# A change to a kernel

A Trainium2 kernel in raw Bass. Each change is traced through the code before it is run; then its result is given, and at the end why.

## The inputs

From the reference program:

~~~python
D_MODEL = 1024
BATCH = 1
SEQ = 128
DEPTH = 2
DEC_BATCH = 1
DEC_SEQ = 512
PAST_LEN = 128
GRID_W = 64
ROPE_THETA = 10000.0
EPS = 1e-6
Q_BLOCK = 128
N_BRANCH = 4
BRANCH_W = D_MODEL // 4
GDN_HEADS = 4
GDN_DK = BRANCH_W // GDN_HEADS
GDN_DV = BRANCH_W // GDN_HEADS
GDN_CHUNK = 64
CONV_K = 5
DIFF_HEADS = 4
DIFF_DV = BRANCH_W // DIFF_HEADS
DIFF_DQK = DIFF_DV // 2
SGU_GROUPS = 4
SGU_DIM = BRANCH_W // SGU_GROUPS
SPATIAL_CHUNK = 128
GQA_HEADS = 4
GQA_KV_HEADS = 2
GQA_DH = BRANCH_W // GQA_HEADS
N_GROUPS = 4
EXPERTS_PER_GROUP = 4
N_EXPERTS = N_GROUPS * EXPERTS_PER_GROUP
TOP_K_INNER = 2
D_EXPERT = D_MODEL // 4
IN_COLS = sum(IN_WIDTHS)
kernel_name = 'hybrid_diffusion_prefix_trunk'
~~~

The reference program's inputs, by name, type and shape:

~~~text
x_prompt: float32 [1, 128, 1024]
x_sample: float32 [1, 512, 1024]
state_gdn: float32 [1, 2, 2, 4, 64, 64]
cache_diff_k: float32 [1, 2, 128, 4, 64]
cache_diff_v: float32 [1, 2, 128, 4, 64]
cache_gqa_k: float32 [1, 2, 128, 2, 64]
cache_gqa_v: float32 [1, 2, 128, 2, 64]
c: float32 [1, 1024]
c_ctx: float32 [1024]
ada_w: float32 [2, 1024, 6144]
ada_b: float32 [2, 6144]
norm1: float32 [2, 1024]
norm2: float32 [2, 1024]
w_in: float32 [2, 1024, 6928]
gdn_conv: float32 [2, 5, 768]
gdn_a_log: float32 [2, 2, 4]
gdn_dt_bias: float32 [2, 2, 4]
gdn_norm: float32 [2, 64]
diff_lambda: float32 [2, 4, 32]
diff_norm: float32 [2, 64]
sgu_norm: float32 [2, 256]
sgu_ws: float32 [2, 4, 128, 128]
sgu_b: float32 [2, 4, 128]
gqa_qnorm: float32 [2, 64]
gqa_knorm: float32 [2, 64]
w_branch: float32 [2, 4, 256, 1024]
w_out: float32 [2, 1024, 1024]
moe_wg: float32 [2, 1024, 4]
moe_bg: float32 [2, 4]
moe_we: float32 [2, 1024, 16]
moe_be: float32 [2, 16]
moe_w1: float32 [2, 16, 1024, 256]
moe_w3: float32 [2, 16, 1024, 256]
moe_w2: float32 [2, 16, 256, 1024]
final_norm: float32 [1024]
~~~

## The kernel

This version passes the check below. Parts that the changes do not touch are left out, as marked.

~~~python
import itertools
import math
from contextlib import ExitStack
import numpy as np
import concourse.bass as bass
from concourse import mybir
F32 = mybir.dt.float32
I32 = mybir.dt.int32
ALU = mybir.AluOpType
ACT = mybir.ActivationFunctionType
AX = mybir.AxisListType
P = 128
D = 1024
KD = D // P
DEPTH = 2
CTX, LAT = 128, 512
T = CTX + LAT
NT = T // P
EPS = 1e-6
GRID_W = 64
H = 4
DK = 64
NQKV = 6
CONV = 5
CONV_IN = CTX + LAT + 4 * (CONV // 2)
CONV_OUT = CONV_IN - 2 * (CONV // 2)
# ... lines 27 to 31 left out
HS = 64
HU = 36
MT = HU // 2
NS = 6
VISITS = HU // NS
PASSES = NS // 2
# ... lines 38 to 44 left out
def constants():
# ... lines 46 to 48 left out
    parts, at, where = [], 0, {}
# ... lines 50 to 71 left out
    row, col = (tok // GRID_W).astype(np.float32), (tok % GRID_W).astype(np.float32)
# ... lines 73 to 75 left out
        ar, ac = row[:, None] * inv[None, :], col[:, None] * inv[None, :]
# ... lines 77 to 82 left out
    put("units", np.tile(HS * np.arange(HU + 1), (P, 1)))
    put("row", np.tile(np.arange(HS), (P, 1)))
# ... lines 85 to 91 left out
    ids = (np.arange(NT)[None, :] * P + i[:, None]).astype(np.int32)
    return np.ascontiguousarray(np.concatenate(parts, 1)), where, layer, ids
XT = 0
MODB = XT + KD * T
PTOK = MODB + 4 * D
MERGED = PTOK
OT = PTOK + NT * D
QPRE = PTOK + NT * TOK_COLS
OALL = QPRE + NQKV * CONV_IN
RING = OALL + NT * D
RING_WORDS = 12288
TMP = RING + RING_WORDS
ARENA = max(TMP + 2048, NS * 6144 + 6400)
class Own:
    def __init__(self, eng, sem):
        self.eng, self.sem, self.n = eng, sem, {}
    def tell(self, ins, sem):
        self.n[sem.name] = self.n.get(sem.name, 0) + 1
        ins.then_inc(sem, 1)
        self.eng.wait_ge(sem, self.n[sem.name])
    def link(self, ins):
        self.tell(ins, self.sem)
    def send(self, ins, sem):
        self.n[sem.name] = self.n.get(sem.name, 0) + 1
        ins.then_inc(sem, 1)
    def settle(self, sem):
        self.eng.wait_ge(sem, self.n[sem.name])
def build(nc, a, outs, where):
    ctx = ExitStack()
    ds = bass.ds
    with ctx:
        def sb(name, shape, dt=F32):
            return ctx.enter_context(nc.sbuf_tensor(name, shape, dt))
        h = sb("h", [P, NT, D])
        CONST_WORDS = sum(w for _, w in where.values())
        consts = sb("consts", [P, max(CONST_WORDS, P + 3 * D)])
        cond = sb("cond", [P, KD, CT])
        arena = sb("arena", [P, ARENA])
        small = sb("small", [P, 788])
        slots = sb("slots", [P, NT * 2], I32)
        slot_cols = sb("slot_cols", [P, MT, 1], I32)
# ... lines 133 to 142 stand in the diff
        gate_rows = nc.dram_tensor("gate_rows", [4 * KD, P, T], F32).ap()
        def c_(name):
            at, w = where[name]
            return consts[:, at:at + w]
        def ar(at, *shape):
            n = int(np.prod(shape))
            v = arena[:, at:at + n]
            if len(shape) == 2:
                v = v.rearrange("p (a b) -> p a b", b=shape[1])
            elif len(shape) == 3:
                v = v.rearrange("p (a b c) -> p a b c", b=shape[1], c=shape[2])
            return v
        def sm(at, *shape):
            n = int(np.prod(shape))
            v = small[:, at:at + n]
            if len(shape) == 2:
                v = v.rearrange("p (a b) -> p a b", b=shape[1])
            elif len(shape) == 3:
                v = v.rearrange("p (a b c) -> p a b c", b=shape[1], c=shape[2])
            return v
        def bank(i, n=1):
            return psum[:, i:i + n, :].rearrange("p a b -> p (a b)")
        ident, ones = c_("ident"), c_("ones")
# ... lines 166 to 168 left out
        def sems(phase, names):
            pool, names = pools[pool_of[phase]], names.split()
            while len(pool) < len(names):
                pool.append(ctx.enter_context(nc.semaphore(f"{pool_of[phase]}{len(pool)}")))
            phase_sems[phase] = pool[:len(names)]
            return dict(zip(names, pool))
# ... lines 175 to 184 left out
        def bc(v, shape, axis):
            return v.unsqueeze(axis).broadcast_to([P, *shape])
# ... lines 187 to 190 left out
        ss, rstd = sm(4, NT), sm(10, NT)
# ... lines 192 to 194 left out
        def load_ada_rows(eng, layer, i0, n, bias, norm, gain, sem, copies=CT):
            for c in range(4):
# ... lines 197 to 200 left out
                if norm:
                    src = a[norm][ds(layer, 1), :].rearrange("a (c j) -> c (a j)", c=4)[c]
                    eng.dma_start(gain[q, :], src.partition_broadcast(copies)).then_inc(sem, 16)
# ... lines 204 to 213 left out
        def ada_row(own, done, row, b, bias, gain):
            add = nc.vector.tensor_tensor(row, psum[:, b, 0:256], bias, ALU.add)
            if gain is None:
                own.tell(add, done)
            else:
                own.link(add)
                own.tell(nc.vector.scalar_tensor_tensor(row, row, 1.0, gain, ALU.add, ALU.mult), done)
# ... lines 221 to 224 left out
        def turn_rows(rows, b):
            for i in range(2):
                for half in range(2):
                    ins = nc.tensor.transpose(psum[:, b, (2 * i + half) * P:(2 * i + half + 1) * P],
                                              rows[:, i, half * P:(half + 1) * P], ident)
            return ins
        def copy_cols(own, b, done):
            for i in range(2):
                src = psum[:, b, 2 * i * P:2 * (i + 1) * P].rearrange("p (w c s) -> p s c w", w=2, c=4)[:, 0:2]
                own.send(nc.vector.tensor_copy(mcol[:, 2 * i:2 * i + 2, :].rearrange("p s (c w) -> p s c w", c=4), src), done)
        def row_of(layer, st, at):
# ... lines 236 to 247 stand in the diff
        B = sems("att", "in_b in_ws osq oreduced ostd own_a own_v own_p sq rstd_in rstd qd_ready roped tr_ps tr_done ctx_out sc_ps "
                        "qstd mx e comb rl pt_ps pt_done o_ps o_done wt_ps wt_done vn z_ps z_done lam_e lam ssd sstd "
                        "vss")
        M = sems("merge", "lg0 lg1 lg2 h_in wo g1 wa0 wa1 wa2 wa3 own_a own_v own_p tr_ps tr_done sig up_ps prod sum "
                          "out_ps gprod w_in scaled modb aw0 aw1 aw2 aw3 rows_in mod_ps row_done stored_mod cols_ps cols h_new std ht_ps "
                          "ht_done lg_ps ht_ps2 ht_done2 gqa_in early xm stored e_in e_out e2_in e2_out assign rank_ps wrow one_hot map_ps slots w_hot wmap_ps")
# ... lines 254 to 259 stand in the diff
        rowsN, biasN, gainN = ar(OALL + 4096, 3, 256), ar(MODB, 3, 256), ar(TMP + 2048, 256)
        TW = 414
        convw, dtb, alog = sm(700, CONV, NQKV), sm(580, 8), sm(588, 8)
        tok_chunks = [(QKV_COLS + at, min(TW, TOK_COLS - at)) for at in range(0, TOK_COLS, TW)]
# ... lines 264 to 273 left out
        xa, xb = slice(CTX, CTX + HALF), slice(CTX + HALF, T)
# ... lines 275 to 320 left out
        def load_later_chunks(sp, S, layer):
# ... lines 322 to 325 left out
            for n in range(3, len(chunks)):
# ... lines 327 to 332 left out
                if m < 6:
                    sp.wait_ge(S["mod_ps"], m)
# ... lines 335 to 342 left out
            sp.wait_ge(S["xm"], NT)
            sp.wait_ge(S["h_out"], 16)
            load_gate_weights(sp, S["gate_w"], 1, layer)
            sp.wait_ge(S["row_done"], 3)
            store_ada(sp, layer, 2, 3, rowsN, S["stored_mod"])
# ... lines 348 to 355 left out
        def turn_tile(pe, S, t):
            pe.wait_ge(S["xm"], t + 1)
            if t >= 2:
# ... lines 359 to 365 stand in the diff
            def project(t, k0, k1):
                if t == 0 and k0 == 0:
                    pe.wait_ge(S["w0"], 16)
# ... lines 369 to 377 left out
            def project_chunk(n):
                w, feat, units, c0 = chunks[n][1], is_feat[n], range(units_in[n]), base_c[n]
# ... lines 380 to 423 left out
            if e:
                pe.wait_ge(S["aw"], 16 * e)
                for m in range(e):
                    ada_half(m % 2, early_slots[m], 2).then_inc(S["mod_ps"], 1)
            for t in range(turned, 1):
                turn_tile(pe, S, t)
            for t in range(NT):
# ... lines 431 to 433 left out
                if t + 1 < NT:
                    if t == 0 and e:
                        pe.wait_ge(S["row_done"], 1)
                    turn_tile(pe, S, t + 1)
                project(t, first_part, KD)
            for n in range(1, len(chunks)):
                m = n - 1 + e
                if m < 6:
                    pe.wait_ge(S["aw"], 16 * (m + 1))
                    ada_half(m % 2, slotN, m // 2).then_inc(S["mod_ps"], 1)
                project_chunk(n)
        def tile_std(own, S, t, junk):
            own.link(nc.scalar.activation(junk, h[:, t, :], ACT.Square, accum_out=ss[:, t:t + 1]))
            own.tell(nc.scalar.activation(rstd[:, t:t + 1], ss[:, t:t + 1], ACT.Sqrt, bias=eps_col, scale=1.0 / D), S["std"])
        def copy_turned(act, own, S, t, ks=range(KD)):
# ... lines 449 to 454 left out
        def copy_even(act, own, S):
# ... lines 456 to 458 left out
            for n in range(1, len(chunks)):
                c0, units = base_c[n], range(units_in[n])
                def first_products():
                    for p in units:
# ... lines 463 to 469 left out
                    first_products()
                    context(0)
                    context(1)
# ... lines 473 to 484 stand in the diff
                ins = nc.vector.tensor_scalar(xt[:, k, 0:P], bank(0, 2)[:, k * P:(k + 1) * P],
                                              mcol[:, 2, k:k + 1], mcol[:, 0, k:k + 1], ALU.mult, ALU.add)
                own.send(ins, S["own_v"] if k < KD - 1 else S["nt_v"])
        def copy_odd(v, own, S, layer):
# ... lines 489 to 491 left out
            v.wait_ge(S["rows_in"], 16 * 8)
# ... lines 493 to 498 left out
            own.link(nc.vector.tensor_tensor(xs2, xs1, x11, ALU.subtract))
            own.link(nc.vector.tensor_tensor(xs3, x11, x21, ALU.subtract))
            own.link(nc.vector.tensor_tensor(xs4, x12, xs2, ALU.subtract))
            for n in range(1, len(chunks)):
                units = range(units_in[n])
# ... lines 504 to 518 left out
                if n in (2, 4, 6)[:3 - e // 2]:
                    r = (n + e) // 2 - 1
                    v.wait_ge(S["mod_ps"], n + e)
# ... lines 522 to 548 left out
        with nc.Block() as block:
# ... lines 550 to 567 left out
            def _(pe):
                pe.wait_ge(PN["ident_in"], 16)
                pe.wait_ge(PN["cond_loaded"], 32)
                nc.tensor.transpose(psum[:, 7, 0:2 * KD], crows[0:2 * KD, :], ident[0:2 * KD, 0:2 * KD]).then_inc(PN["cin_ps"], 1)
# ... lines 572 to 601 left out
            def _(v):
# ... lines 603 to 608 left out
                v.wait_ge(PN["sig"], 1)
# ... lines 610 to 669 left out
        for l in range(DEPTH):
# ... lines 671 to 694 left out
            sig = ar(TMP, 2, CONV_OUT)
# ... lines 696 to 710 left out
            FILL_PRE = 22 * KD + 15
            FILL_K, FILL_KK, FILL_X, FILL_T, FILL_U, FILL_S, FILL_Y = 2, 3, 3, 1, 1, 2, 3
            FILL_LAST = 2
            FILL_STEP = FILL_K + FILL_KK + FILL_X + (len(LEVELS) - 1) * (FILL_T + FILL_U) + 2 * FILL_LAST + FILL_S + FILL_Y
# ... lines 715 to 743 left out
            with nc.Block() as block:
# ... lines 745 to 764 left out
                def _(pe):
# ... lines 766 to 842 left out
                    for step in range(NT):
# ... lines 844 to 897 left out
                        last = step * nl + nl - 1
# ... lines 899 to 905 left out
                        pe.wait_ge(G["xt_new"], 2 * last)
                        pe.wait_ge(G["t_done"], 2 * last + 2)
# ... lines 908 to 914 left out
                        pe.wait_ge(G["zero"], 1)
# ... lines 916 to 927 left out
                        for d, t in enumerate(tiles):
# ... lines 929 to 932 left out
                            ins.then_inc(G["y_ps"], 1)
# ... lines 934 to 947 left out
                def _(act):
# ... lines 949 to 1000 left out
                    for step in range(NT):
                        done = FILL_PRE + FILL_STEP * step + FILL_K + FILL_KK
# ... lines 1003 to 1026 left out
                        for d in range(2):
                            act.wait_ge(G["y_ps"], 2 * step + d + 1)
# ... lines 1029 to 1167 left out
                def _(g):
# ... lines 1169 to 1172 left out
                    for c in range(NQKV):
                        g.wait_ge(G["sig"], c + 1)
# ... lines 1175 to 1190 left out
                    for step in range(NT):
# ... lines 1192 to 1207 left out
                        if step < NT - 1:
                            if step >= 1:
                                g.wait_ge(G["y_ps"], 2 * step)
# ... lines 1211 to 1240 left out
            HEADS = (0, 1, 2, 3, 4, 6, 5, 7)
            units = [(t, j, u) for t in range(NT) for j in HEADS for u in range(2 if j < H else 1)]
# ... lines 1243 to 1266 left out
            with nc.Block() as block:
# ... lines 1268 to 1454 left out
                def _(v):
# ... lines 1456 to 1478 left out
                    v.wait_ge(B["rstd"], 1)
# ... lines 1480 to 1630 left out
            stile, unit, place = sm(744, NT * 2), sm(754, NT * 2), sm(764, NT * 2)
# ... lines 1632 to 1648 left out
            in_unit = ar(RING + 1024, NT * 2, HU)
            id_unit = ar(RING + 1408, NT * 2, HU)
            w_unit = ar(TMP + D, NT * 2, HU)
            slot_w, slot_ctx = sm(60, MT), sm(80, MT)
            g2l, g2d, g2s = (consts[:, P + i * D:P + (i + 1) * D] for i in range(3))
            wup = [ar(i * 4096, 4096) for i in range(NS)]
            XB = NS * 6144
# ... lines 1656 to 1658 left out
            unit_of = lambda u: (u % NS) * VISITS + u // NS
            LAST_UNIT = unit_of(HU - 2)
            column_of = lambda j: (j % PASSES) * VISITS + j // PASSES
            rows_of = lambda name: a[name].rearrange("l e (p k) n -> (l e p) (k n)", p=P)
            w1r, w3r, w2r = rows_of("moe_w1"), rows_of("moe_w3"), rows_of("moe_w2")
            def load_up(u, parts=(0, 1)):
                at = HU if u == 0 and l + 1 == DEPTH else unit_of(u)
                for i in parts:
                    rows = (w1r, w3r)[i]
                    nc.gpsimd.indirect_dma_start(
                        out=wup[u % NS][:, i * 2048:(i + 1) * 2048], out_offset=None, in_=rows,
                        in_offset=bass.IndirectOffsetOnAxis(ap=wrow[:, at, :], axis=0),
                        bounds_check=DEPTH * NE * P - 1, oob_is_err=False).then_inc(waX[u % NS], 16)
            def gather(j):
                nc.gpsimd.indirect_dma_start(
                    out=xg[:, j % 2, :], out_offset=None, in_=tok_rows,
                    in_offset=bass.IndirectOffsetOnAxis(ap=slot_cols[:, column_of(j), :], axis=0)).then_inc(gX[j % 2], 16)
# ... lines 1676 to 1680 left out
            yv = ar(XB + 4352, 2, D)
            fin = [ar(OALL + 4096 - (10 - i) * D, D) for i in range(10)]
            fjunk, fout, fgain = ar(PTOK, D), ar(PTOK + D, NT, D), ar(PTOK + 6 * D, D)
            wbX = [Q[f"wb{i}"] for i in range(NS)]
            last = l == DEPTH - 1
# ... lines 1686 to 1694 stand in the diff
            def merge_sync(sp):
                gates_stored(sp, l, GITEMS)
                sp.wait_ge(B["ctx_out"], 64)
                clear(sp, "att")
                def load_gates(i):
                    if i >= 3:
                        sp.wait_ge(M["sig"], PARTS * (i - 2))
# ... lines 1702 to 1718 left out
                def store_tokens(t):
                    sp.wait_ge(M["xm"], t + 1)
# ... lines 1721 to 1760 left out
                for t in range(NT - 1):
                    store_tokens(t)
                    if l + 1 < DEPTH and t < 2:
                        sp.wait_ge(M["mod_ps"], t + 1)
                        load_ada(2 + t)
                if l + 1 < DEPTH:
# ... lines 1767 to 1772 left out
                sp.wait_ge(M["row_done"], len(modulations))
                store_ada(sp, l, 5, 1, rowsM[:, 0:1, :], M["stored_mod"])
                sp.wait_ge(M["stored"], 16 * NT)
            def experts_sync(sp):
                sp.wait_ge(M["stored_mod"], 16 * stored_rows)
# ... lines 1778 to 1785 stand in the diff
                    sp.wait_ge(X["h_ps"], MT - 2)
                    load_ada_half(sp, l + 1, 2, 0, early_slots[0], X["aw"])
                sp.wait_ge(X["h_ps"], MT - 1)
                clear(sp, "merge")
                if last:
                    sp.dma_start(fgain, a["final_norm"].partition_broadcast(P)).then_inc(X["gain"], 16)
                else:
                    load_ada_half(sp, l + 1, 2, 1, early_slots[1], X["aw"])
                    load_chunk(sp, X, l + 1, 0)
                    load_ada_rows(sp, l + 1, 2, 3, biasN, None, None, X["rows_in"])
                if last:
                    for t in range(NT):
                        sp.wait_ge(X["done"], t + 1)
# ... lines 1799 to 1801 left out
                else:
                    sp.wait_ge(X["fused"], 1)
                    load_chunk(sp, X, l + 1, 1)
                    load_chunk(sp, X, l + 1, 2)
                    sp.wait_ge(X["fused"], NT)
                    load_later_chunks(sp, X, l + 1)
            def merge_tensor(pe):
# ... lines 1809 to 1839 left out
                def turn_h(t):
                    pe.wait_ge(M["h_new"], 2 * t + 2)
                    if t >= 1:
                        pe.wait_ge(M["ht_done"], t)
                    for k in range(KD):
                        ins = nc.tensor.transpose(bank(2, 2)[:, k * P:(k + 1) * P], h[:, t, k * P:(k + 1) * P], ident)
                    ins.then_inc(M["ht_ps"], 1)
                def turn_last(half):
                    pe.wait_ge(M["h_new"], 2 * (NT - 1) + half + 1)
                    if half == 0:
                        pe.wait_ge(M["ht_done"], NT - 1)
                    for k in range(half * KD // 2, (half + 1) * KD // 2):
                        ins = nc.tensor.transpose(bank(2, 2)[:, k * P:(k + 1) * P], h[:, NT - 1, k * P:(k + 1) * P], ident)
                    ins.then_inc(M["ht_ps"] if half == 0 else M["ht_ps2"], 1)
                def logits(t):
                    pe.wait_ge(M["ht_done"], t + 1)
# ... lines 1856 to 1867 left out
                def modulation(n):
                    j = slot_of_half[n]
                    pe.wait_ge(awM[j], 16 * (1 + slot_of_half[:n].count(j)))
                    ada_half(n % 2, slotM[j], bank_of_row[n // 2]).then_inc(M["mod_ps"], 1)
# ... lines 1872 to 1904 left out
                nc.tensor.matmul(totals, c_("before"), assign.rearrange("p t e -> p (t e)"), start=True, stop=False)
# ... lines 1906 to 1927 left out
                if l + 1 < DEPTH:
                    pe.wait_ge(M["row_done"], 3)
                    turn_rows(rowsM[:, 1:3, :], 3).then_inc(M["cols_ps"], 1)
            def experts_tensor(pe):
                def turn(j):
                    pe.wait_ge(gX[j % 2], 16 * (j // 2 + 1))
                    if j >= 1:
                        pe.wait_ge(X["xt_done"], j)
# ... lines 1936 to 1938 left out
                    ins.then_inc(X["xt_ps"], 1)
                def up_last():
                    j, u = MT - 1, HU - 2
                    pe.wait_ge(X["xt_done"], j + 1)
                    pe.wait_ge(waX[u % NS], 32 * (u // NS + 1))
                    pe.wait_ge(X["ht_done"], j - 1)
# ... lines 1945 to 1950 left out
                    ins.then_inc(X["h_ps"], 1)
                def turn_hidden_last():
                    j = MT - 1
                    pe.wait_ge(X["hdn"], j + 1)
                    nc.tensor.transpose(psum[:, 2 + j % 2, 0:P], hid[:, 0:P], ident).then_inc(X["ht_ps"], 1)
                def down_last():
                    j, u = MT - 1, HU - 2
                    pe.wait_ge(X["ht_done"], j + 1)
                    pe.wait_ge(wbX[u % NS], 16 * (u // NS + 1))
                    pe.wait_ge(X["y_v"], j - 1)
# ... lines 1961 to 1965 left out
                    ins.then_inc(X["y_ps"], 1)
                def up(j):
                    pe.wait_ge(X["xt_done"], j + 1)
# ... lines 1969 to 1971 left out
                    if j >= 2:
                        pe.wait_ge(X["ht_done"], j - 1)
# ... lines 1974 to 1979 left out
                    ins.then_inc(X["h_ps"], 1)
                def turn_hidden(j):
                    pe.wait_ge(X["hdn"], j + 1)
# ... lines 1983 to 1985 left out
                    ins.then_inc(X["ht_ps"], 1)
                def down(j):
                    pe.wait_ge(X["ht_done"], j + 1)
# ... lines 1989 to 1991 left out
                    if j >= 2:
                        pe.wait_ge(X["y_v"], j - 1)
# ... lines 1994 to 2001 left out
                    ins.then_inc(X["y_ps"], 1)
                turn(0)
                for j in range(MT + 1):
# ... lines 2005 to 2012 left out
                    elif j >= 1:
# ... lines 2014 to 2016 left out
                    elif j == MT - 1:
                        turn_hidden_last()
                def close_tile(t):
                    b, q = acc_bank[t], slice(t * P, (t + 1) * P)
                    if t == 0:
                        pe.wait_ge(X["xt_done"], MT)
                    if t == 1:
                        pe.wait_ge(X["ht_done"], MT)
                    if t == 4:
                        pe.wait_ge(X["fused"], 1)
                    if t == 2:
# ... lines 2028 to 2041 stand in the diff
                        rows = slice(c * HS, (c + 1) * HS)
# ... lines 2043 to 2051 stand in the diff
                own = Own(act, M["own_a"])
                for t in range(NT):
                    act.wait_ge(M["tr_ps"], t + 1)
                    own.tell(nc.scalar.activation(oT[:, 0:KD - 2, t * P:(t + 1) * P],
# ... lines 2056 to 2058 left out
                for i, (n, c, f, half) in enumerate(gparts):
# ... lines 2060 to 2063 left out
                    own.send(nc.scalar.activation(sg[:, i % 2, :], lgt[j % 3][:, f, half * HT:(half + 1) * HT],
                                                  ACT.Sigmoid), M["sig"])
                act.wait_ge(M["up_ps"], len(gparts))
                for t in range(NT):
                    if t == NT - 1:
                        act.wait_ge(M["ht_ps"], NT)
# ... lines 2070 to 2076 left out
                    if t < NT - 1:
                        act.wait_ge(M["ht_ps"], t + 1)
# ... lines 2079 to 2086 left out
            def experts_scalar(act):
                def evac_x(j):
                    act.wait_ge(X["xt_ps"], j + 1)
                    if j >= 2:
                        act.wait_ge(X["h_ps"], j - 1)
                    nc.scalar.activation(xgT[:, j % 2, :], bank(0, 2), ACT.Copy).then_inc(X["xt_done"], 1)
                act.wait_ge(M["row_done"], len(modulations))
# ... lines 2094 to 2096 left out
                for j in range(MT + 1):
                    if j < MT:
                        act.wait_ge(X["h_ps"], j + 1)
                        if j >= 1:
                            act.wait_ge(X["hdn"], j)
                        fw = 256 if j < MT - 1 else P
                        nc.scalar.activation(sgx[:, 0:fw], psum[:, 2 + j % 2, 0:fw], ACT.Silu).then_inc(X["sig"], 1)
# ... lines 2104 to 2106 left out
                        evac_x(j + 1)
                    if j < MT:
                        act.wait_ge(X["ht_ps"], j + 1)
                        if j >= 1:
# ... lines 2111 to 2119 stand in the diff
                        act.wait_ge(X["y_v"], j)
                        for hf in range(2):
                            if j < MT:
                                at = unit_of(2 * (j - 1) + hf) * HS
                                act.dma_start(y_dram[at:at + HS, :], yv[hf * HS:(hf + 1) * HS, (j - 1) % 2, :])\
                                   .then_inc(stX[(j - 1) % 2], 16)
                            else:
                                at = LAST_UNIT * HS
                                act.dma_start(y_dram[at:at + HS, hf * 512:(hf + 1) * 512],
                                              yv[hf * HS:(hf + 1) * HS, (j - 1) % 2, 0:512]).then_inc(stX[(j - 1) % 2], 16)
                own = Own(act, X["own_a"])
                def std_of(t):
# ... lines 2132 to 2138 stand in the diff
                        std_of(t)
                else:
                    std_of(0)
                    copy_turned(act, own, X, 0, range(KD // 2))
# ... lines 2143 to 2148 left out
            def merge_vector(v):
                own = Own(v, M["own_v"])
# ... lines 2151 to 2153 left out
                for i in range(len(gparts)):
                    v.wait_ge(M["sig"], i + 1)
# ... lines 2156 to 2164 left out
                def invert_std(t):
                    v.wait_ge(M["std"], t + 1)
# ... lines 2167 to 2231 left out
                link(vec.tensor_tensor(over, bc(counts, [16, MAXT], 2), bc(c_("units")[:, 0:MAXT], [16, MAXT], 1),
                                       ALU.is_gt))
# ... lines 2234 to 2255 left out
                    link(vec.tensor_tensor(ge, bc(stile, [NT * 2, HU + 1], 2), bc(c_("units"), [NT * 2, HU + 1], 1),
                                           ALU.is_ge))
                    link(vec.tensor_reduce(unit, ge[:, :, 1:], AX.X, ALU.add))
                    link(vec.scalar_tensor_tensor(place, unit, -float(HS), stile, ALU.mult, ALU.add))
                    link(vec.tensor_tensor(in_row, bc(place, [NT * 2, HS], 2), bc(c_("row"), [NT * 2, HS], 1), ALU.is_equal))
# ... lines 2261 to 2268 left out
                if l + 1 == DEPTH:
# ... lines 2270 to 2272 left out
                    own.tell(vec.tensor_copy(wrow[:, HU:, 0], first_up), M["wrow"])
# ... lines 2274 to 2279 left out
                for k in range(2):
                    q = slice(k * NT, (k + 1) * NT)
                    ins = vec.tensor_tensor(w_unit[:, q, :], in_unit[:, q, :], bc(wtop[:, :, k], [NT, HU], 2), ALU.mult)
                    link(ins) if k == 0 else own.tell(ins, M["w_hot"])
                v.wait_ge(M["map_ps"], 1)
                own.tell(vec.tensor_copy(slot_ids, psum[:, 1, 0:MT]), M["slots"])
# ... lines 2286 to 2299 stand in the diff
                v.wait_ge(M["rows_in"], 16 * (12 if l + 1 < DEPTH else 4))
                for r in range(len(modulations)):
                    v.wait_ge(M["mod_ps"], 2 * r + 2)
                    ada_row(own, M["row_done"], rowsM[:, r, :], bank_of_row[r], biasM[:, r, :], gainM if r == 2 else None)
                if l + 1 < DEPTH:
# ... lines 2305 to 2307 left out
            def experts_vector(v):
                vec = nc.vector
                own = Own(v, X["own_v"])
                def gate_slots(j):
                    at = column_of(j)
# ... lines 2313 to 2319 left out
                def store_y(j):
                    at = column_of(j)
                    if j == MT - 1:
                        v.wait_ge(stX[j % 2], 32 * (j // 2))
                        v.wait_ge(X["y_ps"], j + 1)
# ... lines 2325 to 2327 left out
                    v.wait_ge(X["y_ps"], j + 1)
                    if j >= 2:
                        v.wait_ge(stX[j % 2], 32 * (j // 2))
                    own.tell(vec.scalar_tensor_tensor(yv[:, j % 2, :], bank(4 + 2 * (j % 2), 2), slot_w[:, at:at + 1], g2s,
                                                      ALU.mult, ALU.mult), X["y_v"])
                for j in range(MT + 1):
                    if j < MT:
                        v.wait_ge(X["sig"], j + 1)
                        if j >= 1:
                            v.wait_ge(X["ht_ps"], j)
                        if j == MT - 1:
                            vec.tensor_tensor(hid[:, 0:P], sgx[:, 0:P], psum[:, 2 + j % 2, P:256], ALU.mult)\
                                .then_inc(X["hdn"], 1)
                        else:
                            vec.tensor_tensor(hid.rearrange("p (k q) -> p q k", k=2),
                                          sgx.rearrange("p (q k) -> p q k", k=2),
                                          psum[:, 2 + j % 2, 256:512].rearrange("p (q k) -> p q k", k=2), ALU.mult)\
                            .then_inc(X["hdn"], 1)
# ... lines 2346 to 2372 stand in the diff
                        own.tell(vec.tensor_tensor(h[:, t, :], h[:, t, :], fin[2 * t + 1], ALU.add), X["fused"])
                def final_rows(t):
                    v.wait_ge(X["std"], t + 1)
                    own.link(vec.reciprocal(rstd[:, t:t + 1], rstd[:, t:t + 1]))
                    own.tell(vec.scalar_tensor_tensor(fout[:, t, :], h[:, t, :], rstd[:, t:t + 1], fgain,
# ... lines 2378 to 2393 stand in the diff
                    elif t >= 2:
                        scale_tile(v, own, X, t - 1)
                if last:
# ... lines 2397 to 2399 left out
                if not last:
                    copy_odd(v, own, X, l + 1)
            def merge_gpsimd(g):
                own = Own(g, M["own_p"])
# ... lines 2404 to 2430 left out
                g.wait_ge(M["mod_ps"], 2)
# ... lines 2432 to 2440 left out
            def experts_gpsimd(g):
                def load_down(u):
                    if u >= NS:
                        g.wait_ge(X["y_ps"], (u - NS) // 2 + 1)
                    nc.gpsimd.indirect_dma_start(
                        out=wdn[u % NS], out_offset=None, in_=w2r,
                        in_offset=bass.IndirectOffsetOnAxis(ap=wrow[:, unit_of(u), :], axis=0),
                        bounds_check=DEPTH * NE * P - 1, oob_is_err=False).then_inc(wbX[u % NS], 16)
                g.wait_ge(M["mod_ps"], 2 * len(modulations))
                for j in range(1, MT + 1):
                    if 2 <= j < MT:
                        g.wait_ge(X["xt_ps"], j - 1)
                        gather(j)
                    for u in (2 * j, 2 * j + 1):
                        if u < HU - 1:
                            if u >= NS:
                                g.wait_ge(X["h_ps"], (u - NS) // 2 + 1)
                            if u > 2 or not last:
# ... lines 2459 to 2474 stand in the diff
                @block.sync
                def _(sp):
                    merge_sync(sp)
# ... lines 2478 to 2501 left out
def kernel(**inputs):
# ... lines 2503 to 2505 left out
    table, where, layer, ids = constants()
    arrays, args = {}, {}
    given = {name: np.ascontiguousarray(inputs[name]) for name in _INS}
    given.update(consts=table, layer_consts=layer, ids=ids)
# ... lines 2510 to 2516 left out
~~~

## The check

Each version is built for the chip and then run in the instruction-level simulator with its race detector on. The run must end, and the outputs must be finite and agree with the reference within bounds. A version can fail by a data race, a semaphore race, a deadlock, NaN or inf, wrong values, a read of memory that it has not written, or a refusal by the build. The simulator fills memory that was never written with NaN and refuses most reads of bytes that still belong to an earlier tile.

## Change 1, to the kernel above

~~~diff
--- before.py
+++ after.py
@@ -133,10 +133,11 @@
         slot_ids = slot_cols[:, :, :].rearrange("p j o -> p (j o)")
         wrow = sb("wrow", [P, HU + 1, 1], I32)
         slot_col = sb("slot_col", [P, NT * 2, 1], I32)
+        slot_first = sb("slot_first", [P, 2, 1], I32)
         psum = ctx.enter_context(nc.psum_tensor("psum", [P, 8, 512], F32))
         mod_rows = nc.dram_tensor("mod_rows", [DEPTH, 2, 6 * D], F32).ap()
         tok_rows = nc.dram_tensor("tok_rows", [T, D], F32).ap()
-        y_rows = nc.dram_tensor("y_rows", [(HU - 1) * HS, D], F32).ap()
+        y_rows = nc.dram_tensor("y_rows", [(HU - 1) * HS + 1, D], F32).ap()
         y_last = nc.dram_tensor("y_last", [(HU - 1) * HS, D], F32).ap()
         h_rows = nc.dram_tensor("h_rows", [P, NT, D], F32).ap()
         decay_dram = nc.dram_tensor("decay_rows", [2 * H, LAT], F32).ap()
@@ -236,12 +237,12 @@
             return mod_rows[ds(layer, 1), st, at:at + D].rearrange("a n -> (a n)").partition_broadcast(P)
         N_NAMES = ("h_out gate_w w0 w1 w2 own_a own_v std xm nt_ps nt_done proj_ps evac_a evac_v aw rows_in mod_ps "
                    "row_done stored_mod cx_ps cx_done pr_ps pr_a pr_v tsum nt_v conv_in consts_in ")
-        X_NAMES = "st0 st1 xt_ps xt_done h_ps sig hdn ht_ps ht_done y_ps y_v g2 fused "
+        X_NAMES = "st0 st1 xt_ps xt_done h_ps sig hdn ht_ps ht_done y_ps y_v g2 fused ids hot zero zero_out acc_ps "
         PN = sems("first", N_NAMES + "ctx_in lat_in ident_in zeroed cin_ps cond_loaded sig cond_ready aw0 aw1 aw2 aw3 rows0_in mod0_ps row0_done "
                            "cols_ps cols")
         XN = sems("next", N_NAMES + X_NAMES)
         W = {n: ctx.enter_context(nc.semaphore(n)) for n in "gl_ps gl_done gw0 gw1 gs0 gs1 gs2".split()}
-        XF = sems("last", X_NAMES + "gain own_a own_v std done out ids hot zero zero_out acc_ps")
+        XF = sems("last", X_NAMES + "gain own_a own_v std done out pooled summed")
         G = sems("gdn", "own_a own_v own_p conv sig silu sq ssq sqrt qkn tr_ps tr_done ab_abs "
                         "ab_exp la gcol_ps gcols gexps g_ps kk_ps kq_ps gsub dt bt mm bs t_ps t_done u_ps x_new xt_half xt_new "
                         "xt0 x0_ps x0 g16_ps kk16_ps kk16 e16_in e16_out d16 lb_ps x16 picks ksqs_ps r_new y_ps y_done my_ps o_done kd st_ps s_new s_in s_out zero osig gt_ps gt_done grow_out dec_in")
@@ -254,6 +255,7 @@
         modb = ar(MODB, 4, D)
         xt = ar(XT, KD, T)
         xm2 = ar(TMP, 2, D)
+        first_rows = ar(OALL + 4096 - 10 * D, D)
         ptok = ar(PTOK, NT, TOK_COLS)
         qpre = ar(QPRE, NQKV, CONV_IN)
         slotN = ada_slot(OALL)
@@ -359,7 +361,7 @@
                 pe.wait_ge(S["nt_done"], t - 1)
             for k in range(KD):
                 ins = nc.tensor.transpose(bank(2 * (t % 2), 2)[:, k * P:(k + 1) * P],
-                                          xm2[:, t % 2, k * P:(k + 1) * P], ident)
+                                          rows_at(S, t)[:, k * P:(k + 1) * P], ident)
             ins.then_inc(S["nt_ps"], 1)
         def project_all(pe, S, layer, turned):
             e = EARLY(layer)
@@ -473,12 +475,14 @@
                 else:
                     context(0)
                     first_products()
+        def rows_at(S, t):
+            return first_rows if S is XN and t == 0 else xm2[:, t % 2, :]
         def scale_tile(v, own, S, t):
             v.wait_ge(S["std"], t + 1)
             own.link(nc.vector.reciprocal(rstd[:, t:t + 1], rstd[:, t:t + 1]))
             if t >= 2:
                 v.wait_ge(S["nt_ps"], t - 1)
-            own.tell(nc.vector.tensor_scalar(xm2[:, t % 2, :], h[:, t, :], rstd[:, t:t + 1], None, ALU.mult), S["xm"])
+            own.tell(nc.vector.tensor_scalar(rows_at(S, t), h[:, t, :], rstd[:, t:t + 1], None, ALU.mult), S["xm"])
         def copy_turned_half(v, own, S):
             v.wait_ge(S["nt_ps"], 1)
             for k in range(KD // 2, KD):
@@ -1686,9 +1690,10 @@
             X = XF if last else XN
             stX = [X["st0"], X["st1"]]
             y_dram = y_last if last else y_rows
-            KEPT = 2 if last else 0
+            KEPT, POOLED = 2 if last else 0, 3
+            ZERO_ROW = (HU - 1) * HS
             row_no, tok_f, tok_off = sm(100, HS), sm(164, 2), sm(168, 2, T // HS)
-            hot = ar(0, 2, T)
+            hot = ar(MODB + 1024, 2, T) if last else ar(4096, 2, 512)
             acc_bank = (0, 2, 4, 6, 0)
             fX = [Q["f0"], Q["f1"], Q["f2"], Q["f3"], Q["g0"]]
             fin_count = lambda t: 32 if t < 4 else 16 * (MT // 2) + 32
@@ -1778,8 +1783,7 @@
                 sp.wait_ge(M["wrow"], 1)
                 sp.wait_ge(M["one_hot"], 1)
                 sp.wait_ge(X["xt_ps"], 1)
-                if last:
-                    sp.wait_ge(X["ids"], 1)
+                sp.wait_ge(X["ids"], 1)
                 for st, row in ((1, g2l), (0, g2d)):
                     sp.dma_start(row, row_of(l, st, 5 * D)).then_inc(X["g2"], 16)
                 if not last:
@@ -2028,14 +2032,15 @@
                         pe.wait_ge(X["y_v"], MT - 1)
                     if t == 3:
                         pe.wait_ge(X["y_v"], MT)
-                    for c in range(2):
+                    with_h = t < POOLED
+                    for c in range(2) if with_h else ():
                         nc.tensor.matmul(psum[:, b + c, :], ident, h[:, t, c * 512:(c + 1) * 512], start=True, stop=False)
                     if t == 0:
                         pe.wait_ge(X["hot"], 2)
                         pe.wait_ge(X["y_v"], MT - 1)
                     for c in range(2):
                         nc.tensor.matmul(psum[:, b + c, :], hot[:, 0, q], yv[:, (MT - 2) % 2, c * 512:(c + 1) * 512],
-                                         start=False, stop=False)
+                                         start=not with_h, stop=False)
                     if t == 0:
                         pe.wait_ge(X["y_v"], MT)
                     for c in range(2):
@@ -2043,9 +2048,8 @@
                         ins = nc.tensor.matmul(psum[:, b + c, :], hot[rows, 1, q], yv[rows, (MT - 1) % 2, 0:512],
                                                start=False, stop=True)
                     ins.then_inc(X["acc_ps"], 1)
-                if last:
-                    for t in range(NT):
-                        close_tile(t)
+                for t in range(NT if last else 1):
+                    close_tile(t)
                 if not last:
                     project_all(pe, X, l + 1, 0)
             def merge_scalar(act):
@@ -2111,9 +2115,11 @@
                             act.wait_ge(X["y_ps"], j)
                         nc.scalar.activation(hT[:, 0:fw], psum[:, 2 + j % 2, 0:fw], ACT.Copy)\
                             .then_inc(X["ht_done"], 1)
-                    if last and j == 0:
+                    if j == 0:
                         act.wait_ge(X["zero"], 1)
-                        for u in range(2 * (MT - KEPT), HU - 1):
+                        if not last:
+                            act.dma_start(y_dram[ZERO_ROW:ZERO_ROW + 1, :], yv[0:1, 0, :]).then_inc(X["zero_out"], 16)
+                        for u in range(2 * (MT - 2), HU - 1):
                             at = unit_of(u) * HS
                             act.dma_start(y_dram[at:at + HS, :], yv[0:HS, 0, :]).then_inc(X["zero_out"], 16)
                     if 1 <= j <= MT - KEPT:
@@ -2132,7 +2138,7 @@
                     act.wait_ge(X["fused"], t + 1)
                     if not last and t >= 2:
                         act.wait_ge(X["nt_ps"], t - 1)
-                    tile_std(own, X, t, fjunk if last else xm2[:, t % 2, :])
+                    tile_std(own, X, t, fjunk if last else fin[1] if t == 0 else xm2[:, t % 2, :])
                 own.link(nc.scalar.activation(ss[:, 0:1], eps_col, ACT.Sqrt))
                 if last:
                     for t in range(NT):
@@ -2286,14 +2292,22 @@
                 link(vec.tensor_copy(slots[:, :], stile))
                 link(vec.tensor_copy(slot_col[:, :, 0], slots[:, :]))
                 link(vec.tensor_copy(slot_ctx, slot_ids))
-                if l + 1 == DEPTH:
-                    link(vec.tensor_copy(row_no, c_("row")))
-                    for i in range(2):
-                        at = column_of(MT - 2 + i)
-                        link(vec.tensor_copy(tok_f[:, i:i + 1], slot_ctx[:, at:at + 1]))
-                        ins = vec.tensor_tensor(tok_off[:, i, :], tok_f[:, i:i + 1].broadcast_to([P, T // HS]),
-                                                c_("units")[:, 0:T // HS], ALU.subtract)
-                        link(ins) if i == 0 else own.tell(ins, X["ids"])
+                if l + 1 < DEPTH:
+                    kept, away = sm(188, 2), sm(190, 2)
+                    of_unit = lambda u: in_unit[:, 0::NT, unit_of(u)]
+                    link(vec.tensor_tensor(kept, of_unit(HU - 4), of_unit(HU - 3), ALU.add))
+                    link(vec.tensor_tensor(kept, kept, of_unit(HU - 2), ALU.add))
+                    link(vec.tensor_scalar(away, stile[:, 0::NT], -1.0, float(ZERO_ROW), ALU.mult, ALU.add))
+                    link(vec.tensor_tensor(away, away, kept, ALU.mult))
+                    link(vec.tensor_tensor(away, away, stile[:, 0::NT], ALU.add))
+                    link(vec.tensor_copy(slot_first[:, :, 0], away))
+                link(vec.tensor_copy(row_no, c_("row")))
+                for i in range(2):
+                    at = column_of(MT - 2 + i)
+                    link(vec.tensor_copy(tok_f[:, i:i + 1], slot_ctx[:, at:at + 1]))
+                    ins = vec.tensor_tensor(tok_off[:, i, :], tok_f[:, i:i + 1].broadcast_to([P, T // HS]),
+                                            c_("units")[:, 0:T // HS], ALU.subtract)
+                    link(ins) if i == 0 else own.tell(ins, X["ids"])
                 link(vec.tensor_scalar(slot_ctx, slot_ctx, float(CTX), None, ALU.is_lt))
                 v.wait_ge(M["wmap_ps"], 1)
                 link(vec.tensor_copy(slot_w, psum[:, 5, 128:128 + MT]))
@@ -2346,27 +2360,29 @@
                     if j == 0:
                         v.wait_ge(X["g2"], 32)
                         own.link(vec.tensor_tensor(g2d, g2d, g2l, ALU.subtract))
-                        if last:
-                            own.tell(vec.memset(yv[:, 0, :], 0.0), X["zero"])
-                    if last and j == 1:
-                        v.wait_ge(X["zero_out"], 16 * (2 * KEPT - 1))
+                        own.tell(vec.memset(yv[:, 0, :], 0.0), X["zero"])
+                    if j == 1:
+                        v.wait_ge(X["zero_out"], 16 * (3 if last else 4))
                     if j >= 1:
                         store_y(j - 1)
                     if j < MT:
                         gate_slots(j)
-                    if last and j == MT - 2:
+                    if j == MT - 2:
+                        nb = T // HS if last else P // HS
                         for i in range(2):
-                            own.tell(vec.tensor_tensor(hot[:, i, :].rearrange("p (n r) -> p n r", r=HS),
-                                                       bc(tok_off[:, i, :], [T // HS, HS], 2),
-                                                       bc(row_no, [T // HS, HS], 1), ALU.is_equal), X["hot"])
+                            own.tell(vec.tensor_tensor(hot[:, i, 0:nb * HS].rearrange("p (n r) -> p n r", r=HS),
+                                                       bc(tok_off[:, i, 0:nb], [nb, HS], 2),
+                                                       bc(row_no, [nb, HS], 1), ALU.is_equal), X["hot"])
                 def mix(t):
                     v.wait_ge(fX[t], fin_count(t))
-                    if last:
+                    if last and t >= POOLED:
+                        v.wait_ge(X["pooled"], t - POOLED + 1)
+                    elif last or t == 0:
                         own.link(vec.tensor_tensor(fin[2 * t], fin[2 * t], fin[2 * t + 1], ALU.add))
                     else:
                         own.link(vec.tensor_tensor(h[:, t, :], h[:, t, :], fin[2 * t], ALU.add))
                 def add_in(t):
-                    if last:
+                    if last or t == 0:
                         v.wait_ge(X["acc_ps"], t + 1)
                         own.tell(vec.tensor_tensor(h[:, t, :], fin[2 * t], bank(acc_bank[t], 2), ALU.add), X["fused"])
                     else:
@@ -2378,16 +2394,14 @@
                                                       ALU.mult, ALU.mult), X["done"])
                 if last:
                     v.wait_ge(X["gain"], 16)
-                else:
-                    v.wait_ge(X["rows_in"], 16 * 4)
-                    v.wait_ge(X["mod_ps"], 2)
-                    ada_row(own, X["row_done"], rowsN[:, 0, :], 2, biasN[:, 0, :], None)
                 for t in range(NT):
                     mix(t)
-                    if t == 1 and not last:
+                    add_in(t)
+                    if t == 0 and not last:
                         scale_tile(v, own, X, 0)
-                    add_in(t)
-                    if t == 1 and not last:
+                        v.wait_ge(X["rows_in"], 16 * 4)
+                        v.wait_ge(X["mod_ps"], 2)
+                        ada_row(own, X["row_done"], rowsN[:, 0, :], 2, biasN[:, 0, :], None)
                         copy_turned_half(v, own, X)
                     if last and t >= 1:
                         final_rows(t - 1)
@@ -2459,16 +2473,24 @@
                                 load_up(u)
                     for u in (2 * j - 2, 2 * j - 1)[:2 if j < MT else 1]:
                         load_down(u)
-                if last:
-                    g.wait_ge(X["h_ps"], MT)
+                g.wait_ge(X["h_ps"], MT)
                 for b in range(2):
-                    g.wait_ge(stX[b], 32 * ((MT - KEPT) // 2))
+                    g.wait_ge(stX[b], 32 * ((MT - 2) // 2))
                 for t in range(NT):
+                    if t == 1 and not last:
+                        for b in range(2):
+                            g.wait_ge(stX[b], 32 * (MT // 2))
                     for k in range(2):
+                        place = slot_first[:, k, :] if t == 0 and not last else slot_col[:, k * NT + t, :]
                         nc.gpsimd.indirect_dma_start(
                             out=fin[2 * t + k], out_offset=None, in_=y_dram,
-                            in_offset=bass.IndirectOffsetOnAxis(ap=slot_col[:, k * NT + t, :], axis=0))\
-                            .then_inc(fX[t], 16)
+                            in_offset=bass.IndirectOffsetOnAxis(ap=place, axis=0)).then_inc(fX[t], 16)
+                if last:
+                    own = Own(g, X["summed"])
+                    for t in range(POOLED, NT):
+                        g.wait_ge(fX[t], fin_count(t))
+                        own.tell(nc.gpsimd.tensor_tensor(fin[2 * t], fin[2 * t], fin[2 * t + 1], ALU.add), X["summed"])
+                        nc.gpsimd.tensor_tensor(fin[2 * t], fin[2 * t], h[:, t, :], ALU.add).then_inc(X["pooled"], 1)
                 g.wait_ge(X["fused"], NT)
                 forget(g, "gathers")
             with nc.Block() as block:
~~~

### Trace

1. Hunks in order.
 - Allocations: `slot_first` [P,2,1] I32 (8 bytes per partition) is new; `y_rows` grows by one row, index (36-1)*64 = 2240.
 - Semaphores: `ids hot zero zero_out acc_ps` move into `X_NAMES`, so XN has them too; XF gains `pooled summed`.
 - `first_rows` aliases `fin[0]`; `rows_at` makes tile 0 of XN use it in `turn_tile` and `scale_tile`.
 - `POOLED` = 3, `ZERO_ROW` = 2240; `hot` moves to MODB+1024 (last) or 4096 (not last).
 - sp waits `ids` in both layers.
 - `close_tile`: the identity matmul only for t < 3; one call in layer 0.
 - Scalar: zero stores in both layers; junk of tile 0 is `fin[1]`.
 - Merge vector: `kept`, `away` at small 188..191 fill `slot_first`; `ids` in both layers.
 - Experts vector: memset, `hot`, `mix`, `add_in`, order of `ada_row`.
 - gpsimd: tile 0 gathers early; sums for t = 3, 4 of the last layer.

2. Zero stores. MT = 18, so `range(2 * (MT - 2), HU - 1)` is u = 32, 33, 34: three DMAs, plus the `ZERO_ROW` one in layer 0. The increments are 48 and 64. `v.wait_ge(X["zero_out"], 16 * (3 if last else 4))` needs exactly the full sums. It stands before `store_y(0)`, which overwrites `yv[:, 0]`. Later real stores to units 32..34 wait on `y_v`, hence follow the zeros. ACT's wait for `zero` needs vector's g2 wait; sp's waits there come from merge and from `xt_ps` 1, none from ACT's later work. No cycle.

3. Memset of `yv` in layer 0 at j = 0. `yv` overlaps merge scratch such as `w_unit`. Vector passed `wmap_ps` and `g2` first, and sp issued the g2 loads after `stored_mod`. The sig wait also puts PE past merge. Closed.

4. Early gather counts. Visits 0..15 give each `st` 8*32 = 256, and `32 * ((MT - 2) // 2)` = 256. Could visit 16 meet st0's wait instead? `store_y(16)` first waits `stX[0]` >= 32*8 = 256, and its DMA follows `y_v`. `store_y(17)` does the same on st1. No later increment can substitute. For t = 1 the waits are 288 = 9*32, all stores. The Trainium skill warns about two in-flight DMAs sharing a semaphore; here the whole sum is awaited.

5. Which rows does the early gather read? `unit_of(32), (33), (34)` are 17, 23, 29; the maximum used unit is 34 (u = 29). `in_unit[:, 0::NT, ...]` takes indices 0 and 5, the two choices of tile 0. `away` = (2240 - stile)*kept + stile is 2240 for those units, exact in fp32, and inside 2241 rows. Thus bytes of visits 16 and 17, whose stores may be in flight, are not read. However, `in_=y_dram` names the whole tensor. A detector that takes the operand's full extent rather than the indexed rows would see the stores of visits 16 and 17 unordered with this gather. The printed lines do not decide that; the actual bytes are disjoint.

6. Does a later read of `in_unit` meet a weight load? Its last read used to precede `w_hot`; now `kept` reads it after `map_ps`. If `wdn` lies after the six `wup` buffers, it starts at 24576; the line defining it is left out, as is `TOK_COLS`. With five 414-column chunks, TOK_COLS is at most 2070, RING about 28.5K, and `in_unit` about 29.6K, inside wdn[2]. `load_down(2)` comes at j = 2 after `g.wait_ge(X["xt_ps"], j - 1)`. PE reaches `turn(0)` only after `M["row_done"]`, 3, which vector sends after `kept`. Closed on that layout.

7. `hot` in layer 0 is 4096..5119, in wup[1]. That buffer last serves u = 31 (visit 15); vector writes at j = 16 after sig 17, hence h_ps 17. `biasN` starts at MODB = 8*640 = 5120, just beyond. xt of tile 0 for k = 7 is 4480..4607, and `hot` uses 4096..4223 and 4608..4735. Tile 1's xt touches 4608 only after PE's later transposes. `early_slots[0]` loads after h_ps 16; its address is left out, so a clash cannot be checked. In the last layer 6144..7423 is also in wup[1].

8. Small words: `row_no` 100..163, `tok_f` 164..165, `tok_off` 168..187, `kept` 188..189, `away` 190..191. They are disjoint from each other; the address of `mcol` is left out.

9. Hot matmul in layer 0. nb = 2 fills 128 columns, and q = 0:128. `tok_off` derives from float token ids before `is_lt` overwrites `slot_ctx`. Visits 16 and 17 use columns 11 and 17, the same ones that `store_y` weights. `hot` 2, `y_v` 17 and 18 are awaited. Banks 0 and 1 are free by `xt_done` 18. Identity with start=True opens, the half-row matmuls with stop=True close. With t >= 3 of the last layer, the first hot matmul starts with `not with_h` = True, so stale bits do not survive.

10. Are tokens counted once? Tile 0: redirected entries read zero and arrive by `hot`; others by gather; h by identity. `fin[0] + fin[1] + bank` is right. Tiles 1..4 of layer 0 gather every stored row and add to h as before. In the last layer, t = 3, 4: gpsimd makes fin0 + fin1 + h, vector waits `pooled` 1 and 2, and adds the bank. gpsimd waits `fin_count(t)` (t = 4: 144 + 32) and `summed` between its dependent adds. All operands are SBUF, which GpSimd may use.

11. Does early work overwrite `yv` while ACT's stores read it? On that layout TMP is near 40.8K and `yv` is 41216..43263, so xm2 overlaps both halves. Tile 0 avoids xm2: rows go to `fin[0]`, junk to `fin[1]`, both consumed by `mix(0)` and `add_in(0)` before `fused` 1. Tile 1 writes xm2 only after `fused` 2, which needs f1 = 32, whose gathers waited 288 on both `st`. Closed. `load_chunk` 1 and 2 after `fused` 1: acc_ps implies all downs done, and RING ends at TMP, below `yv`.

12. fin tile 0 writes lie over old wup/wdn; `g.wait_ge(X["h_ps"], MT)` now holds in both layers and closes wup[4]. ptok evacuations over `fin[0]` come in tile 4, after PE turned tile 0.

13. Vector chain at t = 0: `std` 1 follows `fused` 1; `xm` 1 is sent before the wait on `mod_ps` 2. PE runs `close_tile(0)`, the early ada halves into bank 2, then turns tile 0 after xm 1, so banks 0 and 1 have been read. `rows_in` 64 is loaded by sp before its `fused` wait. `nt_ps` 1 follows. No cycle. Tile 1 is scaled at t = 2, as the left `elif` does.

14. Sync's `ids` wait now stands before the g2 loads in both layers. The XN semaphore pool and its clears are left out. XN counts 46 against 45 for PN, a small growth.

15. No certain fault was found. The riskiest new access is the tile 0 gather beside the stores of visits 16 and 17; `link(vec.tensor_copy(slot_first[:, :, 0], away))` keeps the bytes apart, and the `stX` waits cover the rest. A race report over the whole `y_rows` operand is the main remaining danger, then the hidden early slot address. The forecast is a pass, with B as the leading alternative.

Verdict before the run: it passes the check (chance of passing: 66 in 100).

### Result

The version passed the check. It also gave the right result on a Trainium2 chip.

## Why change 1 passed

A near version failed with a data race:

~~~text
RaceCondition: Single-core race (core 0)
WRITE(arena) without proper synchronization with prior op READ(arena) that updates b28 to 272, but this WRITE only waited on b28 >= 256 since its last clear or decrement (17 increments before that are not counted). The prior op is SDMA packets on HWDGE queue of Activation (qActDynamicHW) engines 0,1,2,3,4,5,6,7,8,9,10,11,12,13,14,15 (#45 on engine 0).
Prior Instruction I-9341 : ACT DMACopy wait:S[b38]>=17 out=[dt.float32@y_rows_set+1114112:[[1024, 64], [1, 1024]]] in=[dt.float32@arena_set+41216:[[43264, 64], [1, 1024]]] queue=qActDynamicHW mode=Copy oob_is_err=True cce_op=AluOpType.bypass single_packet=False ant_dge_precooked=False  update:S[b28]+=16
[cut]
~~~

From that version to this one (the hunks that bear on the fault; 2 others are left out):

~~~diff
--- before.py
+++ after.py
@@ -256,4 +256,5 @@
         xt = ar(XT, KD, T)
         xm2 = ar(TMP, 2, D)
+        first_rows = ar(OALL + 4096 - 10 * D, D)
         ptok = ar(PTOK, NT, TOK_COLS)
         qpre = ar(QPRE, NQKV, CONV_IN)
@@ -361,5 +362,5 @@
             for k in range(KD):
                 ins = nc.tensor.transpose(bank(2 * (t % 2), 2)[:, k * P:(k + 1) * P],
-                                          xm2[:, t % 2, k * P:(k + 1) * P], ident)
+                                          rows_at(S, t)[:, k * P:(k + 1) * P], ident)
             ins.then_inc(S["nt_ps"], 1)
         def project_all(pe, S, layer, turned):
@@ -475,4 +476,6 @@
                     context(0)
                     first_products()
+        def rows_at(S, t):
+            return first_rows if S is XN and t == 0 else xm2[:, t % 2, :]
         def scale_tile(v, own, S, t):
             v.wait_ge(S["std"], t + 1)
@@ -480,5 +483,5 @@
             if t >= 2:
                 v.wait_ge(S["nt_ps"], t - 1)
-            own.tell(nc.vector.tensor_scalar(xm2[:, t % 2, :], h[:, t, :], rstd[:, t:t + 1], None, ALU.mult), S["xm"])
+            own.tell(nc.vector.tensor_scalar(rows_at(S, t), h[:, t, :], rstd[:, t:t + 1], None, ALU.mult), S["xm"])
         def copy_turned_half(v, own, S):
             v.wait_ge(S["nt_ps"], 1)
@@ -2136,5 +2139,5 @@
                     if not last and t >= 2:
                         act.wait_ge(X["nt_ps"], t - 1)
-                    tile_std(own, X, t, fjunk if last else xm2[:, t % 2, :])
+                    tile_std(own, X, t, fjunk if last else fin[1] if t == 0 else xm2[:, t % 2, :])
                 own.link(nc.scalar.activation(ss[:, 0:1], eps_col, ACT.Sqrt))
                 if last:
~~~

The change lets vector finish tile 0 of layer 0 while ACT's stores of visits 16 and 17 may still be reading `yv`. The gather for tile 0 waits only `32 * ((MT - 2) // 2)` = 256 per store semaphore. So whatever runs after `add_in(0)` and before the 288 waits must stay off `yv`.

`yv` starts at arena word 41216, the source address in the message, and the trace's layout puts `xm2` across it. The near version put tile 0's scaled rows and ACT's square junk in `xm2[:, t % 2, :]`. Its message reports a write to the arena that had waited only b28 >= 256, while the prior ACT DMA, reading `yv`, brings b28 to 272. Row 1114112/1024 = 1088 = 17*64 is `unit_of(32)`, the first half of visit 16. The later instruction is cut off; likely it is the junk write or the scaled rows.

Here `return first_rows if S is XN and t == 0 else xm2[:, t % 2, :]` and `fin[1] if t == 0` move both writes to words that the tile 0 gathers filled and `add_in(0)` has finished with. Tile 1 reaches `xm2` only after its gathers, which follow `32 * (MT // 2)` = 288. The rule, from the message: a compute write over the source of an ACT DMA needs a wait that shows that DMA complete, such as one that covers the reading DMA's own increment.

The trace in hindsight. The forecast was right. Step 11 decided it: it places `xm2` over `yv` and shows tile 0 kept off it until the 288 waits, which is the near version's race.

One detail of step 12 is false: the `ptok` evacuations over `fin[0]` do not come in tile 4 alone. `fin[0]` starts at OALL - 6144 = 6960 + 5*TOK_COLS and tile 4 of `ptok` at 9216 + 4*TOK_COLS, so for any TOK_COLS below 2256 the last words of tile 3 lie in `fin[0]` too (186 words at the trace's 2070). Its conclusion stands, since PE turns tile 0 before tile 3's products as well.

The result settles for the checker step 5's doubt about `in_=y_dram`: gathers beside the stores of visits 16 and 17 raised no report. It likewise clears the early slot address in step 7, `mcol` in step 8 and the semaphore pool in step 14. Steps 6, 11 and 12 lean on the left-out `TOK_COLS`; the message's 41216 is XB + 4352 and does not depend on it, while the row step 43264 is ARENA = NS * 6144 + 6400 and bounds TMP only from above, at 41216. The chip run gave the right result too, though one run does not prove order.

To carry over. When a wait on a store semaphore is lowered so that a consumer starts before the last stores, check that each write it now allows avoids the source buffer of the stores still in flight, through aliases in a shared arena too, as well as their destination rows.
